# Transformer block with attention, gated recurrence, experts and dense feed-forward layers

A Trainium2 kernel in raw Bass, and a series of changes to it. Each change is traced through the code, then its result is given.

The kernel records instructions into five per-engine queues and emits them with explicit semaphore waits. Each `do` returns a mark, a queue name and a count, and later instructions pass the marks they depend on. Weights stream through ring slots assigned by `chunk`, PSUM is used as eight banks guarded by the marks in `bfree`, and the `tmp` slots are guarded by `tmp_free`. Generators such as `hg_levels`, `at_proj` and `attention` are interleaved by `weave`, which switches between them only at a `yield` or at a generator's end, so the recorded order fixes each engine's program order.

## The inputs

The reference program's inputs, by name, type and shape:

~~~text
x: float32 [1, 512, 1024]
c: float32 [1, 1024]
ada_w: float32 [1, 1024, 6144]
ada_b: float32 [1, 6144]
norm_mix_w: float32 [1, 1024]
norm_ffn_w: float32 [1, 1024]
w_in: float32 [1, 1024, 5376]
q_norm_w: float32 [1, 64]
k_norm_w: float32 [1, 64]
hg_lower_bounds: float32 [1, 2, 512]
hg_norm_w: float32 [1, 128]
w_branch_att: float32 [1, 512, 1024]
w_branch_hg: float32 [1, 512, 1024]
w_out: float32 [1, 1024, 1024]
w_router: float32 [1, 1024, 16]
w_exp_gate: float32 [1, 16, 1024, 2048]
w_exp_up: float32 [1, 16, 1024, 2048]
w_exp_down: float32 [1, 16, 2048, 1024]
g_mix_2: float32 [1, 1024]
w_in_2: float32 [1, 1024, 1536]
b_in_2: float32 [1, 1536]
w_dw_2: float32 [1, 31, 512]
b_dw_2: float32 [1, 512]
ln_g_2: float32 [1, 512]
ln_b_2: float32 [1, 512]
w_pool_2: float32 [1, 4, 128, 128]
s_pool_2: float32 [1, 512]
w_out_2: float32 [1, 1024, 1024]
g_ffn_2: float32 [1, 1024]
w_gate_2: float32 [1, 1024, 2816]
w_up_2: float32 [1, 1024, 2816]
w_down_2: float32 [1, 2816, 1024]
g_final_2: float32 [1024]
~~~

## The kernel

This version passes the check below. Parts that the changes do not touch are left out, as marked.

~~~python
from contextlib import ExitStack
import numpy as np
import concourse.bass as bass
from concourse import mybir
F32 = mybir.dt.float32
F32R = mybir.dt.float32r
ALU = mybir.AluOpType
ACT = mybir.ActivationFunctionType
AX = mybir.AxisListType.X
S, D, TC = 512, 1024, 4
BASE = 16512
KD = D // 128
NE, CAP, FF = 16, 64, 2048
EPS = 1e-6
LEVELS = (1, 2, 4, 8, 16, 32, 64)
WIN = (2, 4, 8, 16)
FT = 22
CST = {}
_o = 0
for _n, _w in (("ident", 128), ("ones", 128), ("tri", 128), ("bo64", 128), ("rot", 128), ("o128", 128),
               ("o512", 128), ("iota", 64), ("popc", 64), ("ropec", 512), ("ropes", 512), ("eps6", 1), ("eps5", 1),
               ("lev", 128 * 7)):
    CST[_n] = (_o, _w)
    _o += _w
NCST = _o
VEC = {}
# ... lines 27 to 32 left out
NVEC = _o
HEAD = -(-(NCST + NVEC + 900) // 8) * 8 + 2048
W, NR0 = 2048, 6
AR = 52992
class Arena:
    def __init__(self, nc):
        self.parts = []
        for name, start, end in (("stay", 0, HEAD), ("ring", HEAD, HEAD + NR0 * W), ("work", HEAD + NR0 * W, AR)):
            self.parts.append((start, end, nc.alloc_sbuf_tensor_at(name, [128, end - start], F32, offset=BASE + 4 * start)))
    def __getitem__(self, where):
        rows, cols = where
        for start, end, tensor in self.parts:
            if start <= cols.start < end:
                assert cols.stop <= end
                return tensor[rows, cols.start - start:cols.stop - start]
class Queue:
    def __init__(self, name):
        self.name, self.items, self.count, self.seen = name, [], 0, {}
    def wait(self, marks):
        for m in marks:
            if m is not None and self.seen.get(m[0], 0) < m[1]:
                self.seen[m[0]] = m[1]
                self.items.append(("wait", m))
    def do(self, fn, *marks):
        self.wait(marks)
        self.count += 1
        self.items.append(("inc", fn, (self.name, 1)))
        return (self.name, self.count)
    def quiet(self, fn, *marks):
        self.wait(marks)
        self.items.append(("run", fn))
    def dma(self, fn, sem, value, *marks):
        self.wait(marks)
        self.items.append(("inc", fn, (sem, 16)))
        return (sem, value)
# ... lines 68 to 75 left out
def build(nc, t, out):
    with ExitStack() as ctx:
        A = Arena(nc)
        PS = ctx.enter_context(nc.psum_tensor("ps", [128, 8, 512], F32))
        pe, dve, act, pool, sp = (Queue(n) for n in ("pe", "dve", "act", "pool", "sp"))
        dsems = {}
        def load(q, dst, src, sem, *marks):
            dsems[sem] = dsems.get(sem, 0) + 16
            return q.dma(lambda e: e.dma_start(dst, src), sem, dsems[sem], *marks)
        top = [0]
        def take(n):
            o = top[0]
            top[0] += n
            assert top[0] <= AR, top[0]
            return o
        def at(o, n):
            return A[:, o:o + n]
        def part(name, o, n, dtype=F32R):
            return nc.alloc_sbuf_tensor_at(name, [128, n], dtype, offset=BASE + 4 * o)
        def raw(o, dims):
            b = A[:, o:o + 1]
            return bass.AP(b.tensor, b.offset, [b.ap[0]] + [list(d) for d in dims])
        def bank(b, n=512, o=0):
            return PS[:, b, o:o + n]
        o_cst, o_vec = take(NCST), take(NVEC)
        def cst(n):
            return at(o_cst + CST[n][0], CST[n][1])
        def vec(n):
            return at(o_vec + VEC[n][0], VEC[n][1])
        def vcol(n, i):
            return at(o_vec + VEC[n][0] + i, 1)
        ident, ones, tri = cst("ident"), cst("ones"), cst("tri")
        sm = take(900)
        sm_top = [sm]
        def small(n):
            o = sm_top[0]
            sm_top[0] += n
            assert sm_top[0] <= sm + 900
            return o
# ... lines 115 to 128 left out
        def chunk(src, shape):
            c = Chunk()
            s = slots[pos[0] % len(slots)]
            pos[0] += 1
            parts = src if isinstance(src, list) else [src]
            uses[s] += len(parts)
            c.slot, c.prev, c.first = s, last_user[s], slot_free[s]
            last_user[s] = c
            c.released = None
            c.mark = (f"r{s}", 16 * uses[s])
            ap = at(ring_o[s], W)
            c.flat = ap
            c.ap = ap.rearrange("p (k n) -> p k n", k=shape[0]) if shape[0] > 1 else ap
            n = shape[0] // len(parts)
            c.parts = [(c.ap if len(parts) == 1 else c.ap[:, n * i:n * i + n, :], v) for i, v in enumerate(parts)]
            chunks.append(c)
            return c
        def add_slot(o, marks):
            s = len(ring_o)
            ring_o.append(o)
            slots.append(s)
            last_user[s], uses[s], slot_free[s] = None, 0, tuple(marks)
        def col_chunk(w, n):
            return chunk(w[:, n * 256:(n + 1) * 256].rearrange("(k p) n -> p k n", p=128), (8, 256))
        m_vec = load(act, at(o_vec, NVEC), t["vec"], "l_vec")
        def reuse(lst):
            out = []
            for x in lst:
                out += list(x) if isinstance(x, list) else [x]
            return out
        bfree = {b: [] for b in range(8)}
        def split(src, hi, lo, *marks, free=(), by=dve):
            a = act.do(lambda e: e.activation(hi, src, ACT.Copy), *marks, *free)
            return by.do(lambda e: e.tensor_tensor(lo, src, hi.bitcast(F32), ALU.subtract), a, *marks, *free)
        class Work:
            def __init__(self, start):
                self.o = start
            def take(self, n):
                o = self.o
                self.o += n
                assert self.o <= AR, self.o
                return o
        wk = Work(work)
        hT = wk.take(4096)
        QQ, KK = wk.take(2048), wk.take(2048)
        TTa, TTb = wk.take(2048), wk.take(1024)
        q0 = wk.take(1024)
        PT = wk.take(4096)
        Vp = wk.take(1024)
        qT = wk.take(2048)
        kd = wk.take(1024)
        va = wk.take(512)
        Pb = wk.take(1536)
        PTa = wk.take(2048)
        oatt = wk.take(2048)
        ohg = wk.take(2048)
        sgh = wk.take(1024)
        tmp = wk.take(2048)
        x_o, xs_o = QQ, PT
        assert PT + 4096 <= qT and QQ + 4096 <= PT
        acc_o, adab_o = tmp, PTa
        xv = t["x"].rearrange("b (c p) d -> p (b c) d", p=128)
        m_zero = pool.do(lambda e: e.memset(at(acc_o, 2048), 0.0))
        m_ab = load(act, A[0:1, acc_o:acc_o + 2048], t["ada_b"][:, 0:2048], "l_ab", m_zero)
        m_cst = load(act, at(o_cst, NCST), t["cst"], "l_cst")
        m_x = load(act, at(x_o, 4096).rearrange("p (c d) -> p c d", c=4), xv, "l_x")
        csg, cact = small(8), small(8)
        a = act.do(lambda e: e.activation(at(csg, 8), vec("c"), ACT.Sigmoid), m_vec)
# ... lines 197 to 202 left out
        b = dve.do(lambda e: e.tensor_tensor(at(lbv, 8), at(lbs, 8), at(lbs, 8), ALU.subtract), b)
        m_lb = dve.do(lambda e: e.tensor_scalar(at(oml, 8), at(lbv, 8), -1.0, 1.0, ALU.mult, ALU.add), b)
        def rms(x, xs, marks, free, scr, scr_marks, part=range(TC)):
            st = small(8)
            outm = []
            for c in part:
                a = act.do(lambda e, c=c: e.activation(at(scr + 1024 * (c % 2), 1024), at(x + 1024 * c, 1024), ACT.Square,
                                                       scale=1.0 / 32, accum_out=at(st + c, 1)),
                           marks[c], *(scr_marks if c == part[0] else ()))
                _, b = rsqrt(at(st + 4 + c, 1), at(st + c, 1), "eps6", a)
                outm.append(dve.do(lambda e, c=c: e.tensor_scalar(at(xs + 1024 * c, 1024), at(x + 1024 * c, 1024),
                                                                  at(st + 4 + c, 1), None, ALU.mult),
                                   b, *(free if c == part[0] else ())))
            return outm
        def rsqrt(dst, src, eps, *marks):
            a = act.do(lambda e: e.activation(dst, src, ACT.Sqrt, bias=cst(eps)), *marks, m_cst)
            return a, dve.do(lambda e: e.reciprocal(dst, dst), a)
        def rsqrt_tile(dst, src, eps, *marks):
            a = act.do(lambda e: e.activation(dst, src, ACT.Ln, bias=cst(eps)), *marks, m_cst)
            return a, act.do(lambda e: e.activation(dst, dst, ACT.Exp, scale=-0.5), a)
        def turn(xs, marks, dst, scale, shift, sc_marks, free, banks, then=None):
            outm = []
            for k in range(KD):
                bk = banks[k % len(banks)]
                for c in range(TC):
                    f = lambda e, k=k, c=c, bk=bk: e.transpose(bank(bk, 128, 128 * c), at(xs + 1024 * c + 128 * k, 128), ident)
                    if c < TC - 1:
                        pe.quiet(f, m_cst, marks[c], *(bfree[bk] if c == 0 else ()))
                    else:
                        p = pe.do(f, m_cst, marks[c])
                fr = free if k == 0 else ()
                if k % 2 == 0:
                    m = dve.do(lambda e, k=k, bk=bk: e.tensor_scalar(
                        dst(k), bank(bk), scale(k), shift(k) if shift else None, ALU.mult,
                        *((ALU.add,) if shift else ())), p, *sc_marks, *fr)
                elif shift:
                    m = act.do(lambda e, k=k, bk=bk: e.activation(dst(k), bank(bk), ACT.Identity,
                                                                  bias=shift(k), scale=scale(k)), p, *sc_marks, *free)
                else:
                    m = act.do(lambda e, k=k, bk=bk: e.activation(dst(k), bank(bk), ACT.Copy,
                                                                  scale=scale(k)), p, *sc_marks, *free)
                bfree[bk] = [m]
                outm.append(m)
                if then:
                    then(k, m)
            return outm
        ada_free = [None]
        ada_m = [None]
        def ada_steps(j, acc_o, *marks, add=False):
            for k in range(KD):
                c = chunk(t["ada_w"][k * 128:(k + 1) * 128, j * 2048:(j + 1) * 2048], (1, 2048))
                if k == 0 and not add:
                    m = dve.do(lambda e, c=c: e.tensor_scalar(at(acc_o, 2048), c.ap, at(cact, 1), None, ALU.mult),
                               c.mark, m_c, ada_free[0], *marks)
                else:
                    m = dve.do(lambda e, c=c, k=k: e.scalar_tensor_tensor(
                        out=at(acc_o, 2048), in0=c.ap, scalar=at(cact + k, 1), in1=at(acc_o, 2048),
                        op0=ALU.mult, op1=ALU.add), c.mark, *((m_c, *marks) if k == 0 else (m,)))
                c.released = ada_m[0] = m
                yield
        def ada_cols(acc_o, half, m, m_bias, bk, o):
            for i in range(8):
                n = half * 1024 + 128 * i
                f = lambda e, n=n, i=i: e.matmul(bank(bk, 1, o + i), at(acc_o + n, 128), ones[:, 0:1], start=True, stop=not m_bias)
                mk = [m, m_cst] + (bfree[bk] if i == 0 else [])
                if m_bias:
                    pe.quiet(f, *mk)
                    f = lambda e, n=n, i=i: e.matmul(bank(bk, 1, o + i), A[0:1, adab_o + n:adab_o + n + 128],
                                                     A[0:1, o_cst + CST["ones"][0]:o_cst + CST["ones"][0] + 1],
                                                     start=False, stop=True)
                    mk = [m_bias]
                p = pe.do(f, *mk)
            return p
        def ada_row(acc_o, half, m, m_bias, dst):
            for i in range(2):
                n = half * 1024 + 512 * i
                bk = 2 + i
                pe.quiet(lambda e, n=n, bk=bk: e.matmul(bank(bk), ones, at(acc_o + n, 512), start=True, stop=False),
                         m, m_cst, *bfree[bk])
                p = pe.do(lambda e, n=n, bk=bk: e.matmul(bank(bk), A[0:1, o_cst + CST["ones"][0]:o_cst + CST["ones"][0] + 128],
                                                         A[0:1, adab_o + n:adab_o + n + 512], start=False, stop=True), m_bias)
                r = act.do(lambda e, i=i, bk=bk: e.activation(at(dst + 512 * i, 512), bank(bk), ACT.Copy), p)
                bfree[bk] = [r]
            return p, r
        def scale_shift(bk, o_sh, o_sc, p, wname):
            sh, sc = small(8), small(8)
            m1 = dve.do(lambda e: e.tensor_copy(at(sh, 8), bank(bk, 8, o_sh)), p)
            m2 = dve.do(lambda e: e.scalar_tensor_tensor(out=at(sc, 8), in0=bank(bk, 8, o_sc), scalar=1.0, in1=vec(wname),
                                                         op0=ALU.add, op1=ALU.mult), p, m_vec)
            bfree[bk] = [m2]
            return sh, sc, m2
        for _ in ada_steps(0, acc_o, m_ab, m_zero, add=True):
            pass
        m_xs = rms(x_o, xs_o, [m_x] * 4, (), oatt, ())
        m_acc = ada_m[0]
        p = ada_cols(acc_o, 0, m_acc, None, 7, 0)
        p = ada_cols(acc_o, 1, m_acc, None, 7, 8)
        sh1, sc1, m_ss1 = scale_shift(7, 0, 8, p, "nmw")
        ada_free[0] = p
        m_hT = turn(xs_o, m_xs, lambda k: at(hT + 512 * k, 512), lambda k: at(sc1 + k, 1), lambda k: at(sh1 + k, 1), [m_ss1], (), [0, 1, 2, 3])
        hTk = lambda k: at(hT + 512 * k, 512)
        p_turn = (pe.name, pe.count)
        dbank = [0]
        def next_bank(banks):
            dbank[0] += 1
            return banks[dbank[0] % len(banks)]
        def dense_T(bk, c, j, rhs, marks, nk=8, off=0, release=True):
            for k in range(nk):
                f = lambda e, k=k: e.matmul(bank(bk), c.ap[:, off + k, 128 * j:128 * j + 128], rhs(k),
                                            start=(k == 0), stop=(k == nk - 1))
                mk = [c.mark, marks[k]] + (bfree[bk] if k == 0 else [])
                if k < nk - 1:
                    pe.quiet(f, *mk)
                else:
                    p = pe.do(f, *mk)
            if release:
                c.released = p
            return p
        def dense_tok(bk, c, tc, n, lhs, marks, o=0):
            for k in range(8):
                f = lambda e, k=k: e.matmul(bank(bk, n, o), lhs(k, tc), c.ap[:, k, 0:n], start=(k == 0), stop=(k == 7))
# ... lines 324 to 330 left out
        hT_lhs = lambda k, tc: at(hT + 512 * k + 128 * tc, 128)
        w_in = t["w_in"]
        DB = [0, 1]
        tmp_free = {i: None for i in range(4)}
        ti = [0]
        def tmp_get():
            i = ti[0] % 4
            ti[0] += 1
            return i, tmp + 512 * i
        hg_free = {"QQ": [p_turn], "KK": [p_turn], "TTa": [p_turn], "TTb": [p_turn], "q0": [p_turn], "PT": [p_turn],
                   "V": [p_turn], "sgh": [p_turn]}
        st = {}
        def hg_proj(pr):
            q_m, f_m, k_m = [None] * 2, {}, {}
            c = col_chunk(w_in, 3 + pr)
            for j in range(2):
                bk = next_bank(DB)
                p = dense_T(bk, c, j, hTk, m_hT)
                i, o = tmp_get()
                a = act.do(lambda e, bk=bk, o=o: e.activation(at(o, 512), bank(bk), ACT.Sigmoid), p, tmp_free[i])
                q_m[j] = dve.do(lambda e, bk=bk, o=o, j=j: e.tensor_tensor(at(q0 + 512 * j, 512), at(o, 512), bank(bk), ALU.mult),
                                a, *hg_free["q0"])
                bfree[bk] = [q_m[j]]
                tmp_free[i] = q_m[j]
                yield
            for dr in range(2):
                c = col_chunk(w_in, 5 + 2 * dr + pr)
                for j in range(2):
                    bk = next_bank(DB)
                    p = dense_T(bk, c, j, hTk, m_hT)
                    v = 4 * dr + 2 * pr + j
                    to = TTa + 1024 * (1 - dr) + 512 * j
                    ko = KK + 1024 * dr + 512 * j
                    qo = QQ + 1024 * (1 - dr) + 512 * j
                    a1 = act.do(lambda e, bk=bk, to=to: e.activation(at(to, 512), bank(bk), ACT.Sigmoid), p, *hg_free["TTa"])
                    a2 = act.do(lambda e, bk=bk, ko=ko: e.activation(at(ko, 512), bank(bk), ACT.Sigmoid, scale=-1.0),
                                *hg_free["KK"])
                    bfree[bk] = [a2]
                    b = dve.do(lambda e, to=to, v=v: e.tensor_scalar(at(to, 512), at(to, 512), at(oml + v, 1), at(lbv + v, 1),
                                                                     ALU.mult, ALU.add), a1, m_lb)
                    b = dve.do(lambda e, to=to: e.tensor_scalar(at(to, 512), at(to, 512), 1e-6, None, ALU.max), b)
                    f_m[dr, j] = b
                    k_m[dr, j] = dve.do(lambda e, ko=ko, v=v: e.tensor_scalar(at(ko, 512), at(ko, 512), at(oml + v, 1), None, ALU.mult), a2)
                    st["q1"] = dve.do(lambda e, qo=qo, to=to, j=j: e.tensor_tensor(at(qo, 512), at(q0 + 512 * j, 512), at(to, 512), ALU.mult),
                                      b, q_m[j], *hg_free["QQ"])
                    yield
            c = col_chunk(w_in, 9 + pr)
            for h in range(2):
                bk = next_bank(DB)
                for tc in (2 * h, 2 * h + 1):
                    p = dense_tok(bk, c, tc, 256, hT_lhs, m_hT, 256 * (tc % 2))
                m = act.do(lambda e, bk=bk, h=h: e.activation(at(Vp + 512 * h, 512), bank(bk), ACT.Copy), p, *hg_free["V"])
                bfree[bk] = [m]
                st["v"] = m
                yield
        def hg_gate(pr, banks):
            c = col_chunk(w_in, 11 + pr)
            for j in range(2):
                bk = next_bank(banks)
                p = dense_T(bk, c, j, hTk, m_hT)
                i, o = tmp_get()
                a = act.do(lambda e, bk=bk, o=o: e.activation(at(o, 512), bank(bk), ACT.Sigmoid), p, tmp_free[i])
                m = dve.do(lambda e, bk=bk, o=o, j=j: e.tensor_tensor(at(sgh + 512 * j, 512), at(o, 512), bank(bk), ALU.mult),
                           a, *hg_free["sgh"])
                bfree[bk] = [m]
                tmp_free[i] = m
                st["sgh"] = m
                yield
        gates = {}
        def branch_gates(n):
            s = slots[pos[0] % len(slots)]
            i = slots.index(s)
            slots[:], pos[0] = slots[i + 1:] + slots[:i], 0
            kept[:] = [s]
            rooms = [ring_o[s] + 512 * i for i in range(4)] + [tmp + 512 * i for i in range(4)]
            fr = [last_user[s].released] * 4 + [None] * 4
            for half in range(n):
                for br in range(2):
                    c = col_chunk(w_in, 13 + 4 * br + half)
                    for j in range(2):
                        x = 4 * half + 2 * br + j
                        for k in range(KD):
                            f = lambda e, c=c, j=j, k=k: e.matmul(bank(2), c.ap[:, k, 128 * j:128 * j + 128], hTk(k),
                                                                  start=(k == 0), stop=(k == KD - 1))
                            if k < KD - 1:
                                pe.quiet(f, c.mark, m_hT[k], *bfree[2])
                            else:
                                c.released = p = pe.do(f, m_hT[k])
                            if k in (1, 3, 5):
                                yield
                        a = act.do(lambda e, o=rooms[x]: e.activation(at(o, 512), bank(2), ACT.Sigmoid), p,
                                   fr[x] if x < 4 else tmp_free[x - 4])
                        bfree[2] = [a]
                        gates[2 * half + j, br] = (rooms[x], a)
                        yield
        kept = []
        def level_mask(li):
            return raw(o_cst + CST["lev"][0] + 128 * li, [(0, 4), (1, 128)]).bitcast(mybir.dt.uint32)
        def hg_levels(pr, HB):
            state = st["q1"]
            diag = lambda hh: raw(PT + 2048 * hh, [(640, 4), (1, 128)])
# ... lines 432 to 448 left out
            for li, h in enumerate(LEVELS + (128, 256)):
# ... lines 450 to 485 left out
                else:
                    for hh in range(2):
                        for dr in range(2):
                            bk = next_bank(HB)
                            for n in range(2):
# ... lines 491 to 493 left out
                                p = pe.do(lambda e, bk=bk, n=n, ko=ko, qo=qo: e.matmul(
                                    bank(bk, 256, 256 * n), at(ko, 128), at(qo, 256), start=True, stop=True),
                                    state, *(bfree[bk] if n == 0 else ()))
                            m = act.do(lambda e, bk=bk, hh=hh, dr=dr: e.activation(
# ... lines 498 to 522 left out
                if h <= 64:
                    for hh, bk in bks:
                        pt_m[hh] = dve.do(lambda e, bk=bk, hh=hh, li=li: e.copy_predicated(
                            diag(hh), level_mask(li),
                            bank(bk).rearrange("p (c i) -> p c i", c=4)), pm[hh], pt_m[hh], m_cst)
                        bfree[bk] = [pt_m[hh]]
                yield
        def raw_ps(bk, o, dims):
            b = PS[:, bk, o:o + 1]
            return bass.AP(b.tensor, b.offset, [b.ap[0]] + [list(d) for d in dims])
        ohg_m = [None] * 4
        hgt = wk.take(1024)
        KC = wk.take(1024)
        def hg_out(pr, HB):
            for hh in range(2):
                bk, bk2 = next_bank(HB), next_bank(HB)
                for jc in range(TC):
                    f = lambda e, bk=bk, jc=jc, hh=hh: e.matmul(bank(bk), at(Vp + 256 * jc + 128 * hh, 128),
                                                                at(PT + 2048 * hh + 512 * jc, 512), start=(jc == 0), stop=(jc == 3))
                    if jc < 3:
                        pe.quiet(f, st["v"], *st["pt", hh], *bfree[bk])
                    else:
                        p = pe.do(f)
                hg_free["PT"], hg_free["V"] = [p], [p]
                yield
                o = ohg + 512 * (2 * pr + hh)
                a = act.do(lambda e, bk=bk: e.activation(at(hgt, 512), bank(bk), ACT.Square), p, st.get("hgt"), st.get("hgt2"))
                p2 = pe.do(lambda e, bk2=bk2: e.matmul(bank(bk2), cst("o128"), at(hgt, 512), start=True, stop=True), a, *bfree[bk2])
                a2, b = rsqrt_tile(at(hgt + 512, 512), bank(bk2), "eps6", p2, st.get("hgt"))
                bfree[bk2] = [a2]
                b = dve.do(lambda e, bk=bk, o=o: e.scalar_tensor_tensor(out=at(o, 512), in0=bank(bk), scalar=vcol("hgw", 0),
                                                                        in1=at(hgt + 512, 512), op0=ALU.mult, op1=ALU.mult), b, p)
                bfree[bk] = [b]
                st["hgt"] = b
                st["hgt2"] = p2
                ohg_m[2 * pr + hh] = dve.do(lambda e, o=o, hh=hh: e.tensor_tensor(at(o, 512), at(o, 512), at(sgh + 512 * hh, 512), ALU.mult),
                                            b, st["sgh"])
                hg_free["sgh"] = [ohg_m[2 * pr + hh]]
                yield
        q_marks, kd_marks = [None] * 4, [None] * 2
        def head_norm(bk, p, wcol, put):
            i, o = tmp_get()
            i2, o2 = tmp_get()
            a = act.do(lambda e: e.activation(at(o, 512), bank(bk), ACT.Square), p, tmp_free[i])
            yield
            b2 = next_bank(AB)
            p2 = pe.do(lambda e: e.matmul(bank(b2), cst("bo64"), at(o, 512), start=True, stop=True), a, *bfree[b2])
            a2, b = rsqrt_tile(at(o, 512), bank(b2), "eps6", p2)
            bfree[b2] = [a2]
            b = dve.do(lambda e: e.scalar_tensor_tensor(out=at(o2, 512), in0=bank(bk), scalar=wcol, in1=at(o, 512),
                                                        op0=ALU.mult, op1=ALU.mult), b, tmp_free[i2], p)
            bfree[bk] = [b]
            yield
            b3 = next_bank(AB)
            p3 = pe.do(lambda e: e.matmul(bank(b3), cst("rot"), at(o2, 512), start=True, stop=True), b, *bfree[b3])
            r = dve.do(lambda e: e.tensor_tensor(at(o, 512), bank(b3), cst("ropes"), ALU.mult), p3)
            bfree[b3] = [r]
            g = pool.do(lambda e: e.tensor_tensor(at(o2, 512), at(o2, 512), cst("ropec"), ALU.mult), b, p3, m_cst)
            m = put(o, o2, r, g)
            tmp_free[i] = tmp_free[i2] = m
        AB = [4, 5]
        def at_proj():
            norms = []
            def q_put(q):
                def put(o, o2, r, g):
                    q_marks[q] = dve.do(lambda e: e.tensor_tensor(at(qT + 512 * q, 512), at(o, 512), at(o2, 512), ALU.add), r, g, p_turn)
                    return q_marks[q]
                return put
            def k_put(o, o2, r, g):
                b = dve.do(lambda e: e.tensor_tensor(at(o2, 512), at(o, 512), at(o2, 512), ALU.add), r, g, p_turn)
                for kv in range(2):
                    for half in range(2):
                        m = act.do(lambda e, kv=kv, half=half: e.activation(
                            A[64 * half:64 * half + 64, kd + 512 * kv:kd + 512 * kv + 512],
                            A[64 * kv:64 * kv + 64, o2:o2 + 512], ACT.Copy), b)
                    kd_marks[kv] = m
                return m
            for n in range(5):
                if n % 2 == 0:
                    c = col_chunk(w_in, n // 2)
                bk = (3, 6, 7)[n % 3]
                p = dense_T(bk, c, n % 2, hTk, m_hT)
                for g in norms:
                    next(g, None)
                norms.append(head_norm(bk, p, vcol("qn" if n < 4 else "kn", 0), q_put(n) if n < 4 else k_put))
                next(norms[-1])
                yield
            bk = 7
            for tc in range(TC):
                for k in range(8):
                    f = lambda e, k=k, tc=tc, bk=bk, c=c: e.matmul(bank(bk, 128, 128 * tc), hT_lhs(k, tc), c.ap[:, k, 128:256],
                                                                   start=(k == 0), stop=(k == 7))
                    if k < 7:
                        pe.quiet(f, m_hT[k], *bfree[bk])
                    else:
                        p = pe.do(f, m_hT[k])
            c.released = p
            for g in norms:
                next(g, None)
            st["va"] = act.do(lambda e, bk=bk: e.activation(at(va, 512), bank(bk), ACT.Copy), p, p_turn)
            bfree[bk] = [st["va"]]
            yield
            for g in norms:
                next(g, None)
            yield
        oatt_m = [None] * 4
        ast = small(4 * 8)
        def attention():
            pfree = [None] * 3
            SB = [3, 4, 5]
            ptfree = None
            steps = [(h, ic) for h in range(8) for ic in range(TC)]
            ready = {}
            pt_done = []
            def scores(n):
                h, ic = steps[n]
                g, po = h // 4, 64 * (h % 2)
                bk, P, so = SB[n % 3], Pb + 512 * (n % 3), ast + 4 * (n % 8)
                qo = qT + 512 * (h // 2) + 128 * ic
                p = pe.do(lambda e: e.matmul(bank(bk), A[po:po + 64, qo:qo + 128], A[po:po + 64, kd + 512 * g:kd + 512 * g + 512],
                                             start=True, stop=True), q_marks[h // 2], kd_marks[g], *bfree[bk])
                b = dve.do(lambda e: e.tensor_reduce(at(so, 1), bank(bk), AX, ALU.max), p)
                b = dve.do(lambda e: e.tensor_scalar(at(so + 1, 1), at(so, 1), -0.125, None, ALU.mult), b)
                a = act.do(lambda e: e.activation(at(P, 512), bank(bk), ACT.Exp, bias=at(so + 1, 1), scale=0.125,
                                                  accum_out=at(so + 2, 1)), b, pfree[n % 3])
                bfree[bk] = [a]
                b = dve.do(lambda e: e.reciprocal(at(so + 3, 1), at(so + 2, 1)), a)
                ready[n] = dve.do(lambda e: e.tensor_scalar(at(P, 512), at(P, 512), at(so + 3, 1), None, ALU.mult), b)
            scores(0)
            yield
            scores(1)
            yield
            for n, (h, ic) in enumerate(steps):
                g, po = h // 4, 64 * (h % 2)
                if n + 2 < len(steps):
                    scores(n + 2)
                    yield
                P = Pb + 512 * (n % 3)
                for jc in range(TC):
                    f = lambda e, P=P, jc=jc: e.transpose(bank(6, 128, 128 * jc), at(P + 128 * jc, 128), ident)
                    if jc < 3:
                        pe.quiet(f, ready[n], *bfree[6])
                    else:
                        p = pe.do(f)
                pfree[n % 3] = p
                m = act.do(lambda e, ic=ic: e.activation(raw(PTa + 128 * ic, [(512, 4), (1, 128)]),
                                                         bank(6).rearrange("p (j i) -> p j i", j=4), ACT.Copy), p, ptfree)
                bfree[6] = [m]
                pt_done.append(m)
                if ic < TC - 1:
                    continue
                yield
                for jc in range(TC):
                    f = lambda e, jc=jc, g=g, po=po: e.matmul(PS[po:po + 64, 7, :], at(va + 128 * jc + 64 * g, 64),
                                                              at(PTa + 512 * jc, 512), start=(jc == 0), stop=(jc == 3))
                    if jc < 3:
                        pe.quiet(f, st["va"], *pt_done, *(bfree[7] if h % 2 == 0 else ()))
                    else:
                        p = pe.do(f)
                ptfree = p
                pt_done = []
                if h % 2:
                    oatt_m[h // 2] = act.do(lambda e, h=h: e.activation(at(oatt + 512 * (h // 2), 512), bank(7), ACT.Copy), p, *m_xs)
                    bfree[7] = [oatt_m[h // 2]]
        def weave(*gens, until=None):
            gens = [g if isinstance(g, tuple) else (g, 1) for g in gens]
            while gens:
                for g in list(gens):
                    for _ in range(g[1]):
                        try:
                            next(g[0])
                        except StopIteration:
                            gens.remove(g)
                            if g[0] is until:
                                return
                            break
        def seq(*gens):
            for g in gens:
                yield from g
        weave(hg_proj(0))
        att, hg = seq(hg_gate(0, [3, 6]), at_proj(), attention()), hg_proj(1)
        lv = seq(hg_levels(0, [0, 1, 2]), hg_out(0, [0, 1, 2]))
        weave(lv, att, until=lv)
        weave(hg, att, until=hg)
        lv, fill = seq(hg_levels(1, DB), hg_out(1, DB)), seq(hg_gate(1, [2]), branch_gates(2))
        weave(fill, lv, fill, att, fill, att, fill)
        mg = QQ
        MBK = [0, 1, 2, 3, 4, 5, 6, 7]
        mg_m = [None] * 8
        mt = [PT + 512 * i for i in range(8)]
        phase_m = [ohg_m[0], ohg_m[1], ohg_m[2], ohg_m[3]] + oatt_m
        hg_end = hg_free["QQ"] + hg_free["PT"] + hg_free["TTa"] + hg_free["q0"]
        acc2 = TTa
        m_ab = load(act, A[0:1, adab_o:adab_o + 2048], t["ada_b"][:, 2048:4096], "l_ab", *oatt_m, (pe.name, pe.count))
        sh2, sc2 = small(8), small(8)
        def modulation(m_ab):
            yield from ada_steps(1, acc2, *hg_end)
            _, m_gate1 = ada_row(acc2, 0, ada_m[0], m_ab, gate1_o)
            p = ada_cols(acc2, 1, ada_m[0], m_ab, 7, 0)
            ada_free[0] = p
            m_shift = dve.do(lambda e: e.tensor_copy(at(sh2, 8), bank(7, 8)), p)
            bfree[7] = [m_shift]
            m_ab = load(act, A[0:1, adab_o:adab_o + 2048], t["ada_b"][:, 4096:6144], "l_ab", p)
            yield from ada_steps(2, acc2)
            p = ada_cols(acc2, 0, ada_m[0], m_ab, 7, 0)
            m_scale = dve.do(lambda e: e.scalar_tensor_tensor(out=at(sc2, 8), in0=bank(7, 8), scalar=1.0, in1=vec("nfw"),
                                                              op0=ALU.add, op1=ALU.mult), p, m_vec)
            bfree[7] = [m_scale]
            p, m_gate2 = ada_row(acc2, 1, ada_m[0], m_ab, gate2_o)
            return m_gate1, m_shift, m_scale, p, m_gate2
        mod, mod_end = modulation(m_ab), None
        def mod_step():
            try:
                next(mod)
            except StopIteration as end:
                return end.value
        for half in range(4):
            if half >= 2:
                c0 = col_chunk(w_in, 13 + half)
                c1 = col_chunk(w_in, 17 + half)
            cols = slice(256 * half, 256 * half + 256)
            cb = chunk([t[n][:, cols].rearrange("(k p) n -> p k n", p=128) for n in ("w_branch_att", "w_branch_hg")], (8, 256))
            for j in range(2):
# ... lines 746 to 750 left out
                else:
                    s0, s1 = mt[4 * (d % 2)], mt[4 * (d % 2) + 1]
                    p0 = dense_T(bb[0], c0, j, hTk, m_hT)
                    a0 = act.do(lambda e, s0=s0, b=bb[0]: e.activation(at(s0, 512), bank(b), ACT.Sigmoid), p0, *hg_end, mg_m[d - 2])
                    bfree[bb[0]] = [a0]
                    p1 = dense_T(bb[1], c1, j, hTk, m_hT)
                    a1 = act.do(lambda e, s1=s1, b=bb[1]: e.activation(at(s1, 512), bank(b), ACT.Sigmoid), p1, mg_m[d - 2])
                    bfree[bb[1]] = [a1]
                p2 = dense_T(bb[2], cb, j, lambda k: at(oatt + 512 * k, 512), oatt_m, nk=4)
                b2 = dve.do(lambda e, s0=s0, b=bb[2]: e.tensor_tensor(at(s0, 512), at(s0, 512), bank(b), ALU.mult), p2, a0)
                bfree[bb[2]] = [b2]
                p3 = dense_T(bb[3], cb, j, lambda k: at(ohg + 512 * k, 512), ohg_m, nk=4, off=4)
                b3 = dve.do(lambda e, s1=s1, b=bb[3]: e.tensor_tensor(at(s1, 512), at(s1, 512), bank(b), ALU.mult), p3, a1)
                bfree[bb[3]] = [b3]
                mg_m[d] = dve.do(lambda e, s0=s0, s1=s1, d=d: e.tensor_tensor(at(mg + 512 * d, 512), at(s0, 512), at(s1, 512), ALU.add),
                                 b2, b3, *fr)
                for _ in range(1 if half < 2 else 3):
# ... lines 768 to 773 left out
        X = hT
        X = AR - 4096
        m_x2 = None
        res_t = PT
        def residual_out(w, lhs, marks, X, xm, gate, gate_m, tmps, t_free, banks, then):
            cs = [col_chunk(w, n) for n in range(4)]
            for h in range(2):
                for n, c in enumerate(cs):
# ... lines 782 to 798 left out
        X = qT
# ... lines 800 to 807 left out
        def first_norm(h, m):
            m_X.extend([m, m])
            m_xs2.extend(rms(X, xs2, [m] * 4, [p_branch], oatt, [p_branch], (2 * h, 2 * h + 1)))
# ... lines 811 to 824 left out
        def behind(k, m):
            m_h2.append(m)
            if k >= 2:
                logits(k - 2)
# ... lines 829 to 893 left out
        YE = w2.take(1024)
        OH = [w2.take(256), w2.take(256)]
        OHW = w2.take(512)
        OHWT = w2.take(512)
# ... lines 898 to 1041 left out
        U = w1.take(4 * 542)
# ... lines 1043 to 1063 left out
        def tget():
            i = tn_[0] % 4
            tn_[0] += 1
            return i, tp + 512 * i
        pool_t = [w2.take(544), w2.take(544)]
        DG = w1.take(31 * 128)
# ... lines 1070 to 1100 left out
        def pool_in(g, c):
            pool_dense(g, c)
            pool_window(g)
        def pool_dense(g, c):
            bk = next_bank([0, 1, 2, 3])
            po_m[g] = bk, dense_T(bk, c, g % 2, xn, m_xn)
# ... lines 1107 to 1173 left out
        XH = part("xh", tq + 2048, 4096)
# ... lines 1175 to 1177 left out
        WH = [part(f"wh{i}", wo + 4096 * i, 2048) for i in range(2)]
        WL = [part(f"wl{i}", wo + 4096 * i + 2048, 2048) for i in range(2)]
        XL = part("xl", w2.take(4096), 4096)
# ... lines 1181 to 1184 left out
        def second_norm(h, m):
            m_X2.extend([m, m])
            m_xs.extend(rms(X, xs4, [m] * 4, y_end, scr, y_end, (2 * h, 2 * h + 1)))
# ... lines 1188 to 1193 left out
        def split_chunk(c, by=dve):
            i = wn[0] % 2
            wn[0] += 1
            m = c.released = split(c.flat, WH[i][:, :], WL[i][:, :], c.mark, free=w_free[i], by=by)
            return i, m
# ... lines 1199 to 1211 left out
        def down_chunk(n):
            return chunk(t["w_down_2"][n * 256:(n + 1) * 256, :].rearrange("(k p) n -> p k n", p=128), (2, 1024))
# ... lines 1214 to 1216 left out
        def split_x(k, m):
            nonlocal gate_w
            if k == 0:
                gate_w = split_chunk(col_chunk(t["w_gate_2"], 0), pool)
            m_x3.append(split(hidf[:, 4096 + 512 * k:4608 + 512 * k], XH[:, 512 * k:512 * k + 512], XL[:, 512 * k:512 * k + 512], m, free=end2))
# ... lines 1222 to 1248 left out
        def hid_parts(n):
            o = 2048 * (n % 2)
            return XH[:, o:o + 1024], XH[:, o + 1024:o + 2048]
        mh_next = split(hidf[:, 0:1024], *hid_parts(0), hm[1], free=[p])
        for n in range(FT // 2):
            i, m = down_w[n % 2]
            z = n % 2
            HH, HL = hid_parts(n)
# ... lines 1257 to 1299 left out
        sems = {n: ctx.enter_context(nc.semaphore(n)) for n in
# ... lines 1301 to 1303 left out
        def _(e):
            sp.emit(e, sems)
        @block.scalar
        def _(e):
            act.emit(e, sems)
        @block.vector
        def _(e):
            dve.emit(e, sems)
        @block.gpsimd
        def _(e):
            pool.emit(e, sems)
        @block.tensor
        def _(e):
            pe.emit(e, sems)
def constants():
    p = np.arange(128)
    c = np.zeros((128, NCST), np.float32)
    def put(n, v):
        c[:, CST[n][0]:CST[n][0] + CST[n][1]] = v
    put("ident", np.eye(128))
# ... lines 1324 to 1351 left out
_BIG = ["ada_w", "w_in", "w_branch_att", "w_branch_hg", "w_out", "w_exp_gate", "w_exp_up", "w_exp_down",
        "w_in_2", "w_out_2", "w_gate_2", "w_up_2", "w_down_2"]
def kernel(**inputs):
# ... lines 1355 to 1360 left out
    def cols(a, k):
        return np.ascontiguousarray(a).reshape(k, 128).T
# ... lines 1363 to 1376 left out
    for n, a in arrays.items():
        feed[f"in_{n}"] = a
        t[n] = nc.dram_tensor(f"in_{n}", a.shape, mybir.dt.from_np(a.dtype), kind="ExternalInput").ap()
    out = nc.dram_tensor("out_0", (1, S, D), F32, kind="ExternalOutput").ap()
# ... lines 1381 to 1384 left out
~~~

## The check

Each version is built for the chip and then run in the instruction-level simulator with its race detector on. The run must end, and the outputs must be finite and agree with the reference within bounds. A version can fail by a data race (a PSUM bank conflict among them), a semaphore race, a deadlock, NaN or inf, wrong values, a read of memory that it has not written, or a refusal by the build. The simulator fills memory that was never written with NaN and refuses most reads of bytes that still belong to an earlier tile.

## Change 1, to the kernel above

~~~diff
--- before.py
+++ after.py
@@ -703,7 +703,7 @@
         att, hg = seq(hg_gate(0, [3, 6]), at_proj(), attention()), hg_proj(1)
         lv = seq(hg_levels(0, [0, 1, 2]), hg_out(0, [0, 1, 2]))
         weave(lv, att, until=lv)
-        weave(hg, att, until=hg)
+        weave(hg, (att, 2), until=hg)
         lv, fill = seq(hg_levels(1, DB), hg_out(1, DB)), seq(hg_gate(1, [2]), branch_gates(2))
         weave(fill, lv, fill, att, fill, att, fill)
         mg = QQ
~~~

The change advances `att` two steps, instead of one, for each step of `hg` while `hg_proj(1)` is woven with the attention branch. Two things are to be checked: whether every `tmp_get` slot shared by `hg_proj` and `head_norm` carries a current `tmp_free` mark when it is taken again, and whether ring slots are still released in an order that lets every `col_chunk` load proceed.

`weave(lv, att, until=lv)` gives `att` one step per step of `lv`, and `lv` has 13 printed yields: nine levels and four in `hg_out`. `att` needs two steps for `hg_gate` and seven for `at_proj`, and the last `head_norm` ends in its ninth step, before `hg_proj(1)` starts. Each `head_norm` closes with `tmp_free[i] = tmp_free[i2] = m`, and `m` follows every access of both slots. `hg_proj` hands `tmp_free[i]` to its Sigmoid. In the changed weave `att` is inside `attention`, which never calls `tmp_get`, so the marks are current.

`attention` calls no `chunk` either. The four `col_chunk` calls of `hg_proj(1)` keep their order, and so do the PE instructions that release them; only attention instructions are placed between. Those wait solely on marks of instructions recorded earlier, and they use banks 3 to 7 against `DB = [0, 1]`. PE is therefore never held by something recorded behind it, each slot is released in turn, and every load proceeds.

Verdict: it passes the check.

Result: the version passed the check.

## Change 2, to the kernel above

~~~diff
--- before.py
+++ after.py
@@ -291,12 +291,13 @@
                                                          op0=ALU.add, op1=ALU.mult), p, m_vec)
             bfree[bk] = [m2]
             return sh, sc, m2
-        for _ in ada_steps(0, acc_o, m_ab, m_zero, add=True):
+        scr1 = ohg - 0
+        m_xs = rms(x_o, xs_o, [m_x] * 4, (), oatt, ())
+        for _ in ada_steps(0, acc_o):
             pass
-        m_xs = rms(x_o, xs_o, [m_x] * 4, (), oatt, ())
         m_acc = ada_m[0]
-        p = ada_cols(acc_o, 0, m_acc, None, 7, 0)
-        p = ada_cols(acc_o, 1, m_acc, None, 7, 8)
+        p = ada_cols(acc_o, 0, m_acc, m_ab, 7, 0)
+        p = ada_cols(acc_o, 1, m_acc, m_ab, 7, 8)
         sh1, sc1, m_ss1 = scale_shift(7, 0, 8, p, "nmw")
         ada_free[0] = p
         m_hT = turn(xs_o, m_xs, lambda k: at(hT + 512 * k, 512), lambda k: at(sc1 + k, 1), lambda k: at(sh1 + k, 1), [m_ss1], (), [0, 1, 2, 3])
~~~

The change moves `rms` ahead of `ada_steps(0, acc_o)`, starts the accumulation without `add=True`, and passes `m_ab` to `ada_cols` so that matmuls add the bias. Two things are to be checked: whether the row at `adab_o` holds `ada_b` when `ada_cols` reads it, and whether the first write of `acc_o` is ordered after the `m_zero` memset and the `l_ab` load.

The first `l_ab` load writes `A[0:1, acc_o:acc_o + 2048]`, and `acc_o, adab_o = tmp, PTa` are separate `wk.take` areas. With `m_ab` passed, the second matmul of `ada_cols` reads `A[0:1, adab_o + n:adab_o + n + 128]`. Up to there the printed code writes the work area at `tmp`, at `x_o` (`QQ`, 4096 columns), at `xs_o` (`PT`, 4096 columns, ending by `qT`) and at the scratch `oatt`. None of these reaches `PTa`. The loads into `adab_o` stand after the attention weaves. The wait on `l_ab` is met, yet at n = 0 PE reads a row that nothing has written.

The second place holds. ACT waits for `m_zero`, issues `l_ab`, then issues the 128-partition `l_cst` load on all 16 engines. The Trainium skill's DMA page states that an increment lands only after every earlier write from its engine, so `l_cst` at 16 covers `l_ab`. In `rms`, Sqrt waits for `m_cst` and DVE's reciprocal waits for Sqrt, ahead of the first `acc_o` write.

Verdict: it reads memory that it has not written, or goes out of bounds.

Result: the version read memory that it had not written, or went out of bounds.

~~~text
RuntimeError: Attempt to read data for sbuf tensor work_51 (id: 8) accessed memory that's uninitialized
~~~

## Change 3, on top of change 1

~~~diff
--- before.py
+++ after.py
@@ -600,14 +600,14 @@
             for n in range(5):
                 if n % 2 == 0:
                     c = col_chunk(w_in, n // 2)
-                bk = (3, 6, 7)[n % 3]
+                bk = (0, 1, 7)[n % 3]
                 p = dense_T(bk, c, n % 2, hTk, m_hT)
                 for g in norms:
                     next(g, None)
                 norms.append(head_norm(bk, p, vcol("qn" if n < 4 else "kn", 0), q_put(n) if n < 4 else k_put))
                 next(norms[-1])
                 yield
-            bk = 7
+            bk = 1
             for tc in range(TC):
                 for k in range(8):
                     f = lambda e, k=k, tc=tc, bk=bk, c=c: e.matmul(bank(bk, 128, 128 * tc), hT_lhs(k, tc), c.ap[:, k, 128:256],
@@ -700,9 +700,8 @@
             for g in gens:
                 yield from g
         weave(hg_proj(0))
-        att, hg = seq(hg_gate(0, [3, 6]), at_proj(), attention()), hg_proj(1)
-        lv = seq(hg_levels(0, [0, 1, 2]), hg_out(0, [0, 1, 2]))
-        weave(lv, att, until=lv)
+        weave(seq(hg_levels(0, [2, 3, 6]), hg_out(0, [2, 3, 6])), seq(hg_gate(0, DB), at_proj()))
+        att, hg = attention(), hg_proj(1)
         weave(hg, (att, 2), until=hg)
         lv, fill = seq(hg_levels(1, DB), hg_out(1, DB)), seq(hg_gate(1, [2]), branch_gates(2))
         weave(fill, lv, fill, att, fill, att, fill)
~~~

The change puts the `at_proj` projections on banks 0, 1 and 7 and the value projection on bank 1, woven with `hg_levels` and `hg_out` on banks 2, 3 and 6. Two things are to be checked: whether the key `head_norm` has finished reading its bank before the value projection writes bank 1, and whether the two woven streams use disjoint banks while results are live.

`(0, 1, 7)[n % 3]` gives the key, n = 4, bank 1. When the loop ends its `head_norm` has run only up to the Square, so `bfree[1]` still holds the mark of n = 1. The value projection writes bank 1 on that old mark. Then `for g in norms` records the key's `p2`, Ln, Exp and the DVE `scalar_tensor_tensor` that reads bank 1, waiting for Exp and the key's `p`. Next comes the ACT Copy into `va`, which also reads bank 1 and waits only for `p` and `p_turn`. It stands behind Exp on ACT and passes no `bfree`. DVE and ACT read one bank with nothing between them, and the Trainium skill's PSUM page counts two engines' reads of one bank and quadrant as a collision.

The key values are also overwritten before DVE reads them. That would show only in the compared outputs, so the collision is met first.

The second place holds: `hg_levels` and `hg_out` draw from 2, 3 and 6, the other stream from 0, 1, 7 and `AB = [4, 5]`.

Verdict: it fails with a data race.

Result: the version failed with a data race.

~~~text
PsumBankConflict: PSUM bank conflict (core 0): DVE READ(ps) and the earlier Activation READ(ps) both use PSUM bank 1, partitions 0-31, and nothing orders them: the earlier instruction is Activation instruction #57 and engine DVE is only synchronized with Activation instructions through #56. Two engines may not access one 2048-byte PSUM bank within the same 32-partition quadrant at the same time, reads included and whether or not their bytes overlap (here partitions 0-127 on Activation and 0-127 on DVE): the bank is one single-ported RAM per partition and the hardware does not arbitrate. On trn2 the NEFF runs to completion and NRT reports TRAINIUM_NC_ERROR_TYPE_PSUM_COLLISION (NRT_EXEC_COMPLETED_WITH_ERR, code 1004), a colliding read can return corrupted data and a colliding Activation or DVE write is mostly dropped; measured for every pairing of a PE write, an Activation read or write and a DVE read or write in one block, clean across quadrants and across banks. Order the two with a semaphore wait, or put them on different banks. (neuron-cc's scheduler fences such pairs, in a pass concourse does not run; Tile serializes the accesses to each PSUM bank.)
[cut]
~~~

## Change 4, on top of change 1

~~~diff
--- before.py
+++ after.py
@@ -600,7 +600,7 @@
             for n in range(5):
                 if n % 2 == 0:
                     c = col_chunk(w_in, n // 2)
-                bk = (3, 6, 7)[n % 3]
+                bk = (0, 1, 7)[n % 3]
                 p = dense_T(bk, c, n % 2, hTk, m_hT)
                 for g in norms:
                     next(g, None)
@@ -700,9 +700,8 @@
             for g in gens:
                 yield from g
         weave(hg_proj(0))
-        att, hg = seq(hg_gate(0, [3, 6]), at_proj(), attention()), hg_proj(1)
-        lv = seq(hg_levels(0, [0, 1, 2]), hg_out(0, [0, 1, 2]))
-        weave(lv, att, until=lv)
+        weave(seq(hg_levels(0, [2, 3, 6]), hg_out(0, [2, 3, 6])), seq(hg_gate(0, DB), at_proj()))
+        att, hg = attention(), hg_proj(1)
         weave(hg, (att, 2), until=hg)
         lv, fill = seq(hg_levels(1, DB), hg_out(1, DB)), seq(hg_gate(1, [2]), branch_gates(2))
         weave(fill, lv, fill, att, fill, att, fill)
~~~

The change puts the `at_proj` projections on banks 0, 1 and 7, and weaves `hg_gate` and `at_proj` with `hg_levels` and `hg_out` on banks 2, 3 and 6. Two things are to be checked: whether bank 7 is released by its `head_norm` before the value projection writes it, and whether the shared `dbank` counter gives `hg_levels` and `hg_out` distinct banks for live results.

Bank 7 goes to n = 2 only. At n = 3, `next(g, None)` runs that norm's second segment, whose `scalar_tensor_tensor` is the last read of the bank and sets `bfree[bk] = [b]`. This `b` follows the Square through `p2`, Ln and Exp. The value projection comes two steps later and passes `*bfree[bk]`, so it waits for that read. The key sits in bank 1, which nothing claims before its norm goes on. Banks 0 and 1 are reused at n = 3 and n = 4, after norms 0 and 1 set `bfree` at n = 1 and n = 2.

`hg_levels` and `hg_out` draw from 2, 3 and 6, while the other stream draws from 0, 1, 7 and `AB`. A stream is interrupted only at a `yield`, so `next_bank(HB), next_bank(HB)` in `hg_out` takes consecutive counts, which differ modulo 3. Its `bk` stays live across a yield, but no other stream can draw it. In the printed level branch a bank that comes round again is written only after `bfree[bk]`. In the printed lines, results keep their banks until they are read.

Verdict: it passes the check.

Result: the version passed the check.

## Change 5, on top of change 4

~~~diff
--- before.py
+++ after.py
@@ -564,7 +564,6 @@
             i, o = tmp_get()
             i2, o2 = tmp_get()
             a = act.do(lambda e: e.activation(at(o, 512), bank(bk), ACT.Square), p, tmp_free[i])
-            yield
             b2 = next_bank(AB)
             p2 = pe.do(lambda e: e.matmul(bank(b2), cst("bo64"), at(o, 512), start=True, stop=True), a, *bfree[b2])
             a2, b = rsqrt_tile(at(o, 512), bank(b2), "eps6", p2)
@@ -572,7 +571,6 @@
             b = dve.do(lambda e: e.scalar_tensor_tensor(out=at(o2, 512), in0=bank(bk), scalar=wcol, in1=at(o, 512),
                                                         op0=ALU.mult, op1=ALU.mult), b, tmp_free[i2], p)
             bfree[bk] = [b]
-            yield
             b3 = next_bank(AB)
             p3 = pe.do(lambda e: e.matmul(bank(b3), cst("rot"), at(o2, 512), start=True, stop=True), b, *bfree[b3])
             r = dve.do(lambda e: e.tensor_tensor(at(o, 512), bank(b3), cst("ropes"), ALU.mult), p3)
@@ -582,13 +580,22 @@
             tmp_free[i] = tmp_free[i2] = m
         AB = [4, 5]
         def at_proj():
-            norms = []
-            def q_put(q):
-                def put(o, o2, r, g):
-                    q_marks[q] = dve.do(lambda e: e.tensor_tensor(at(qT + 512 * q, 512), at(o, 512), at(o2, 512), ALU.add), r, g, p_turn)
-                    return q_marks[q]
-                return put
-            def k_put(o, o2, r, g):
+            for n in range(2):
+                c = col_chunk(w_in, n)
+                for j in range(2):
+                    bk = next_bank(DB)
+                    p = dense_T(bk, c, j, hTk, m_hT)
+                    yield
+                    q = 2 * n + j
+                    def put(o, o2, r, g, q=q):
+                        q_marks[q] = dve.do(lambda e: e.tensor_tensor(at(qT + 512 * q, 512), at(o, 512), at(o2, 512), ALU.add), r, g, p_turn)
+                        return q_marks[q]
+                    head_norm(bk, p, vcol("qn", 0), put)
+                    yield
+            c = col_chunk(w_in, 2)
+            bk = next_bank(DB)
+            p = dense_T(bk, c, 0, hTk, m_hT)
+            def put(o, o2, r, g):
                 b = dve.do(lambda e: e.tensor_tensor(at(o2, 512), at(o, 512), at(o2, 512), ALU.add), r, g, p_turn)
                 for kv in range(2):
                     for half in range(2):
@@ -597,17 +604,9 @@
                             A[64 * kv:64 * kv + 64, o2:o2 + 512], ACT.Copy), b)
                     kd_marks[kv] = m
                 return m
-            for n in range(5):
-                if n % 2 == 0:
-                    c = col_chunk(w_in, n // 2)
-                bk = (0, 1, 7)[n % 3]
-                p = dense_T(bk, c, n % 2, hTk, m_hT)
-                for g in norms:
-                    next(g, None)
-                norms.append(head_norm(bk, p, vcol("qn" if n < 4 else "kn", 0), q_put(n) if n < 4 else k_put))
-                next(norms[-1])
-                yield
-            bk = 7
+            head_norm(bk, p, vcol("kn", 0), put)
+            yield
+            bk = next_bank(DB)
             for tc in range(TC):
                 for k in range(8):
                     f = lambda e, k=k, tc=tc, bk=bk, c=c: e.matmul(bank(bk, 128, 128 * tc), hT_lhs(k, tc), c.ap[:, k, 128:256],
@@ -617,13 +616,8 @@
                     else:
                         p = pe.do(f, m_hT[k])
             c.released = p
-            for g in norms:
-                next(g, None)
             st["va"] = act.do(lambda e, bk=bk: e.activation(at(va, 512), bank(bk), ACT.Copy), p, p_turn)
             bfree[bk] = [st["va"]]
-            yield
-            for g in norms:
-                next(g, None)
             yield
         oatt_m = [None] * 4
         ast = small(4 * 8)
@@ -700,7 +694,7 @@
             for g in gens:
                 yield from g
         weave(hg_proj(0))
-        weave(seq(hg_levels(0, [2, 3, 6]), hg_out(0, [2, 3, 6])), seq(hg_gate(0, DB), at_proj()))
+        weave(seq(hg_levels(0, [2, 3, 6, 7]), hg_out(0, [2, 3, 6, 7])), seq(hg_gate(0, DB), at_proj()))
         att, hg = attention(), hg_proj(1)
         weave(hg, (att, 2), until=hg)
         lv, fill = seq(hg_levels(1, DB), hg_out(1, DB)), seq(hg_gate(1, [2]), branch_gates(2))
~~~

The change removes both yields from `head_norm`, calls it directly in a rewritten `at_proj` on `DB` banks, and adds bank 7 to `hg_levels` and `hg_out`. Two things are to be checked: whether a plain call of `head_norm` records all its instructions and sets its marks, and whether the shared `dbank` counter never hands out a bank whose result is still unread.

With both `yield` lines gone, no `yield` is left in the body of `head_norm`, so it is an ordinary function and `head_norm(bk, p, vcol("qn", 0), put)` runs at once. The call records the Square, `p2`, the `rsqrt_tile` pair, `scalar_tensor_tensor`, `p3` and the rest. It sets `bfree[bk]`, `bfree[b2]`, `bfree[b3]` and both `tmp_free` entries. The default `q=q` in `put` fixes the index, so `q_marks[0]` to `q_marks[3]` are filled, and the key's `put` fills `kd_marks`.

A query projection stays in bank 0 or 1 over the one `yield` before its norm. The stream that runs then draws only from 2, 3, 6 and 7, and `hg_gate` is already finished in the same `seq`. The value projection may draw the key's bank, but the key's norm has been recorded and `*bfree[bk]` waits for its DVE read. Each `AB` bank is drawn and released inside one call. In `hg_out`, `bk` and `bk2` come from consecutive counts, distinct among four banks, and remain untouched by `at_proj`.

Verdict: it passes the check.

Result: the version passed the check.

## Change 6, on top of change 4

~~~diff
--- before.py
+++ after.py
@@ -582,13 +582,22 @@
             tmp_free[i] = tmp_free[i2] = m
         AB = [4, 5]
         def at_proj():
-            norms = []
-            def q_put(q):
-                def put(o, o2, r, g):
-                    q_marks[q] = dve.do(lambda e: e.tensor_tensor(at(qT + 512 * q, 512), at(o, 512), at(o2, 512), ALU.add), r, g, p_turn)
-                    return q_marks[q]
-                return put
-            def k_put(o, o2, r, g):
+            for n in range(2):
+                c = col_chunk(w_in, n)
+                for j in range(2):
+                    bk = next_bank(DB)
+                    p = dense_T(bk, c, j, hTk, m_hT)
+                    yield
+                    q = 2 * n + j
+                    def put(o, o2, r, g, q=q):
+                        q_marks[q] = dve.do(lambda e: e.tensor_tensor(at(qT + 512 * q, 512), at(o, 512), at(o2, 512), ALU.add), r, g, p_turn)
+                        return q_marks[q]
+                    yield from head_norm(bk, p, vcol("qn", 0), put)
+                    yield
+            c = col_chunk(w_in, 2)
+            bk = next_bank(DB)
+            p = dense_T(bk, c, 0, hTk, m_hT)
+            def put(o, o2, r, g):
                 b = dve.do(lambda e: e.tensor_tensor(at(o2, 512), at(o, 512), at(o2, 512), ALU.add), r, g, p_turn)
                 for kv in range(2):
                     for half in range(2):
@@ -597,17 +606,9 @@
                             A[64 * kv:64 * kv + 64, o2:o2 + 512], ACT.Copy), b)
                     kd_marks[kv] = m
                 return m
-            for n in range(5):
-                if n % 2 == 0:
-                    c = col_chunk(w_in, n // 2)
-                bk = (0, 1, 7)[n % 3]
-                p = dense_T(bk, c, n % 2, hTk, m_hT)
-                for g in norms:
-                    next(g, None)
-                norms.append(head_norm(bk, p, vcol("qn" if n < 4 else "kn", 0), q_put(n) if n < 4 else k_put))
-                next(norms[-1])
-                yield
-            bk = 7
+            yield from head_norm(bk, p, vcol("kn", 0), put)
+            yield
+            bk = next_bank(DB)
             for tc in range(TC):
                 for k in range(8):
                     f = lambda e, k=k, tc=tc, bk=bk, c=c: e.matmul(bank(bk, 128, 128 * tc), hT_lhs(k, tc), c.ap[:, k, 128:256],
@@ -617,13 +618,8 @@
                     else:
                         p = pe.do(f, m_hT[k])
             c.released = p
-            for g in norms:
-                next(g, None)
             st["va"] = act.do(lambda e, bk=bk: e.activation(at(va, 512), bank(bk), ACT.Copy), p, p_turn)
             bfree[bk] = [st["va"]]
-            yield
-            for g in norms:
-                next(g, None)
             yield
         oatt_m = [None] * 4
         ast = small(4 * 8)
@@ -700,7 +696,7 @@
             for g in gens:
                 yield from g
         weave(hg_proj(0))
-        weave(seq(hg_levels(0, [2, 3, 6]), hg_out(0, [2, 3, 6])), seq(hg_gate(0, DB), at_proj()))
+        weave(seq(hg_levels(0, [2, 3, 6, 7]), hg_out(0, [2, 3, 6, 7])), seq(hg_gate(0, DB), at_proj()))
         att, hg = attention(), hg_proj(1)
         weave(hg, (att, 2), until=hg)
         lv, fill = seq(hg_levels(1, DB), hg_out(1, DB)), seq(hg_gate(1, [2]), branch_gates(2))
~~~

The change rewrites `at_proj` to run each `head_norm` through `yield from` on `DB` banks, and gives `hg_levels` and `hg_out` bank 7 as well. Two things are to be checked: whether each projection's bank and `tmp` slots stay unclaimed across the yields of `head_norm`, and whether interleaved `next_bank` calls on `dbank` leave `hg_levels` and `hg_out` with distinct banks for live results.

Each query projection draws `bk = next_bank(DB)`, yields once (the key does not), and then, like the key, passes through the two yields of `head_norm`; `bfree[bk] = [b]` is set between those two. `yield from` suspends `at_proj` itself, so no second projection is started in the meantime, and `hg_gate`, the other user of `DB` in this weave, ended earlier in the same `seq`. The woven stream draws from 2, 3, 6 and 7. Slots `i` and `i2` are held over the same yields. The printed callers of `tmp_get` are `hg_proj`, `hg_gate` and `head_norm`, and none of them runs beside this norm. Both `tmp_free` entries are set before the next norm begins.

`next_bank` indexes by the shared count, so calls of `at_proj` shift which entry of `HB` comes next. In `hg_out` both banks are drawn in one expression with no yield between, so their counts differ by one and map to different entries of four. `at_proj` draws only 0, 1, 4 and 5 and cannot take `bk` during its yield. `b2` and `b3` each receive their `bfree` mark before the following yield.

Verdict: it passes the check.

Result: the version passed the check.

## Change 7, on top of change 4

~~~diff
--- before.py
+++ after.py
@@ -564,7 +564,6 @@
             i, o = tmp_get()
             i2, o2 = tmp_get()
             a = act.do(lambda e: e.activation(at(o, 512), bank(bk), ACT.Square), p, tmp_free[i])
-            yield
             b2 = next_bank(AB)
             p2 = pe.do(lambda e: e.matmul(bank(b2), cst("bo64"), at(o, 512), start=True, stop=True), a, *bfree[b2])
             a2, b = rsqrt_tile(at(o, 512), bank(b2), "eps6", p2)
@@ -582,13 +581,22 @@
             tmp_free[i] = tmp_free[i2] = m
         AB = [4, 5]
         def at_proj():
-            norms = []
-            def q_put(q):
-                def put(o, o2, r, g):
-                    q_marks[q] = dve.do(lambda e: e.tensor_tensor(at(qT + 512 * q, 512), at(o, 512), at(o2, 512), ALU.add), r, g, p_turn)
-                    return q_marks[q]
-                return put
-            def k_put(o, o2, r, g):
+            for n in range(2):
+                c = col_chunk(w_in, n)
+                for j in range(2):
+                    bk = next_bank(DB)
+                    p = dense_T(bk, c, j, hTk, m_hT)
+                    yield
+                    q = 2 * n + j
+                    def put(o, o2, r, g, q=q):
+                        q_marks[q] = dve.do(lambda e: e.tensor_tensor(at(qT + 512 * q, 512), at(o, 512), at(o2, 512), ALU.add), r, g, p_turn)
+                        return q_marks[q]
+                    yield from head_norm(bk, p, vcol("qn", 0), put)
+                    yield
+            c = col_chunk(w_in, 2)
+            bk = next_bank(DB)
+            p = dense_T(bk, c, 0, hTk, m_hT)
+            def put(o, o2, r, g):
                 b = dve.do(lambda e: e.tensor_tensor(at(o2, 512), at(o, 512), at(o2, 512), ALU.add), r, g, p_turn)
                 for kv in range(2):
                     for half in range(2):
@@ -597,17 +605,9 @@
                             A[64 * kv:64 * kv + 64, o2:o2 + 512], ACT.Copy), b)
                     kd_marks[kv] = m
                 return m
-            for n in range(5):
-                if n % 2 == 0:
-                    c = col_chunk(w_in, n // 2)
-                bk = (0, 1, 7)[n % 3]
-                p = dense_T(bk, c, n % 2, hTk, m_hT)
-                for g in norms:
-                    next(g, None)
-                norms.append(head_norm(bk, p, vcol("qn" if n < 4 else "kn", 0), q_put(n) if n < 4 else k_put))
-                next(norms[-1])
-                yield
-            bk = 7
+            yield from head_norm(bk, p, vcol("kn", 0), put)
+            yield
+            bk = next_bank(DB)
             for tc in range(TC):
                 for k in range(8):
                     f = lambda e, k=k, tc=tc, bk=bk, c=c: e.matmul(bank(bk, 128, 128 * tc), hT_lhs(k, tc), c.ap[:, k, 128:256],
@@ -617,13 +617,8 @@
                     else:
                         p = pe.do(f, m_hT[k])
             c.released = p
-            for g in norms:
-                next(g, None)
             st["va"] = act.do(lambda e, bk=bk: e.activation(at(va, 512), bank(bk), ACT.Copy), p, p_turn)
             bfree[bk] = [st["va"]]
-            yield
-            for g in norms:
-                next(g, None)
             yield
         oatt_m = [None] * 4
         ast = small(4 * 8)
@@ -700,7 +695,7 @@
             for g in gens:
                 yield from g
         weave(hg_proj(0))
-        weave(seq(hg_levels(0, [2, 3, 6]), hg_out(0, [2, 3, 6])), seq(hg_gate(0, DB), at_proj()))
+        weave(seq(hg_levels(0, [2, 3, 6, 7]), hg_out(0, [2, 3, 6, 7])), seq(hg_gate(0, DB), at_proj()))
         att, hg = attention(), hg_proj(1)
         weave(hg, (att, 2), until=hg)
         lv, fill = seq(hg_levels(1, DB), hg_out(1, DB)), seq(hg_gate(1, [2]), branch_gates(2))
~~~

The change drops the first yield of `head_norm`, runs it through `yield from` in a rewritten `at_proj` on `DB` banks, and adds bank 7 to `hg_levels` and `hg_out`. Two things are to be checked: whether interleaved `next_bank` calls on `dbank` ever leave a live bank with a stale `bfree` entry, and whether the `tmp` slots held over the remaining yield stay unclaimed.

After `dense_T` a query's bank, 0 or 1, is live over one `yield` of `at_proj`, with an older mark in `bfree[bk]`. Only `hg_levels` and `hg_out` can run there, and their lists hold 2, 3, 6 and 7. `head_norm` then records the Square, `p2`, Ln, Exp and `scalar_tensor_tensor` without a break and sets `bfree[b2] = [a2]` and `bfree[bk] = [b]`, so at its remaining `yield` neither bank has an unread result. `b3` is drawn after that yield and marked by `r` in the same step. The key goes from `dense_T` straight into its norm, and the value projection follows its end and passes `*bfree[bk]`. In `hg_out`, `bk` and `bk2` come from consecutive counts and differ.

Over the remaining yield `i` and `i2` hold the reciprocal root and the scaled projection. `yield from` keeps `at_proj` suspended, `hg_gate` is finished, and the other printed caller, `hg_proj`, runs only before and after this weave. `tmp_free[i] = tmp_free[i2] = m` is set before any new `tmp_get` by the next norm.

Verdict: it passes the check.

Result: the version passed the check.

## Change 8, on top of change 4

~~~diff
--- before.py
+++ after.py
@@ -572,7 +572,6 @@
             b = dve.do(lambda e: e.scalar_tensor_tensor(out=at(o2, 512), in0=bank(bk), scalar=wcol, in1=at(o, 512),
                                                         op0=ALU.mult, op1=ALU.mult), b, tmp_free[i2], p)
             bfree[bk] = [b]
-            yield
             b3 = next_bank(AB)
             p3 = pe.do(lambda e: e.matmul(bank(b3), cst("rot"), at(o2, 512), start=True, stop=True), b, *bfree[b3])
             r = dve.do(lambda e: e.tensor_tensor(at(o, 512), bank(b3), cst("ropes"), ALU.mult), p3)
@@ -582,13 +581,22 @@
             tmp_free[i] = tmp_free[i2] = m
         AB = [4, 5]
         def at_proj():
-            norms = []
-            def q_put(q):
-                def put(o, o2, r, g):
-                    q_marks[q] = dve.do(lambda e: e.tensor_tensor(at(qT + 512 * q, 512), at(o, 512), at(o2, 512), ALU.add), r, g, p_turn)
-                    return q_marks[q]
-                return put
-            def k_put(o, o2, r, g):
+            for n in range(2):
+                c = col_chunk(w_in, n)
+                for j in range(2):
+                    bk = next_bank(DB)
+                    p = dense_T(bk, c, j, hTk, m_hT)
+                    yield
+                    q = 2 * n + j
+                    def put(o, o2, r, g, q=q):
+                        q_marks[q] = dve.do(lambda e: e.tensor_tensor(at(qT + 512 * q, 512), at(o, 512), at(o2, 512), ALU.add), r, g, p_turn)
+                        return q_marks[q]
+                    yield from head_norm(bk, p, vcol("qn", 0), put)
+                    yield
+            c = col_chunk(w_in, 2)
+            bk = next_bank(DB)
+            p = dense_T(bk, c, 0, hTk, m_hT)
+            def put(o, o2, r, g):
                 b = dve.do(lambda e: e.tensor_tensor(at(o2, 512), at(o, 512), at(o2, 512), ALU.add), r, g, p_turn)
                 for kv in range(2):
                     for half in range(2):
@@ -597,17 +605,9 @@
                             A[64 * kv:64 * kv + 64, o2:o2 + 512], ACT.Copy), b)
                     kd_marks[kv] = m
                 return m
-            for n in range(5):
-                if n % 2 == 0:
-                    c = col_chunk(w_in, n // 2)
-                bk = (0, 1, 7)[n % 3]
-                p = dense_T(bk, c, n % 2, hTk, m_hT)
-                for g in norms:
-                    next(g, None)
-                norms.append(head_norm(bk, p, vcol("qn" if n < 4 else "kn", 0), q_put(n) if n < 4 else k_put))
-                next(norms[-1])
-                yield
-            bk = 7
+            yield from head_norm(bk, p, vcol("kn", 0), put)
+            yield
+            bk = next_bank(DB)
             for tc in range(TC):
                 for k in range(8):
                     f = lambda e, k=k, tc=tc, bk=bk, c=c: e.matmul(bank(bk, 128, 128 * tc), hT_lhs(k, tc), c.ap[:, k, 128:256],
@@ -617,13 +617,8 @@
                     else:
                         p = pe.do(f, m_hT[k])
             c.released = p
-            for g in norms:
-                next(g, None)
             st["va"] = act.do(lambda e, bk=bk: e.activation(at(va, 512), bank(bk), ACT.Copy), p, p_turn)
             bfree[bk] = [st["va"]]
-            yield
-            for g in norms:
-                next(g, None)
             yield
         oatt_m = [None] * 4
         ast = small(4 * 8)
@@ -700,7 +695,7 @@
             for g in gens:
                 yield from g
         weave(hg_proj(0))
-        weave(seq(hg_levels(0, [2, 3, 6]), hg_out(0, [2, 3, 6])), seq(hg_gate(0, DB), at_proj()))
+        weave(seq(hg_levels(0, [2, 3, 6, 7]), hg_out(0, [2, 3, 6, 7])), seq(hg_gate(0, DB), at_proj()))
         att, hg = attention(), hg_proj(1)
         weave(hg, (att, 2), until=hg)
         lv, fill = seq(hg_levels(1, DB), hg_out(1, DB)), seq(hg_gate(1, [2]), branch_gates(2))
~~~

The change drops the second yield of `head_norm`, runs it through `yield from` in a rewritten `at_proj` on `DB` banks, and adds bank 7 to `hg_levels` and `hg_out`. Two things are to be checked: whether the projection's bank stays unclaimed over the remaining yield until `bfree[bk]` is set, and whether `dbank` gives `hg_levels` and `hg_out` distinct banks for live results.

The remaining `yield` stands after the Square, so the projection's bank is still to be read by `scalar_tensor_tensor` and `bfree[bk]` carries an older mark. The bank is 0 or 1 from `DB`. While `yield from` holds `at_proj` there, the only other generator of the weave draws from 2, 3, 6 and 7, and `hg_gate` is over. The resumed segment records `p2`, the root, the DVE read and `bfree[bk] = [b]` before a new `next_bank(DB)` is reached. The value projection, which may draw the key's bank, passes that mark.

`b2` and `b3` are now drawn in one segment with no yield between. Their counts differ by one, so they are the two different banks 4 and 5, each guarded by its own `bfree`. Calls from `at_proj` advance `dbank` between steps of the other stream, but `hg_out` draws `bk` and `bk2` in one expression, giving different entries of a list of four. In the printed level branch a matmul that returns to a bank passes `bfree[bk]`. In the printed lines, live results keep distinct banks.

Verdict: it passes the check.

Result: the version passed the check.
